# A change to a kernel

A Trainium2 kernel in raw Bass. Each change is traced through the code before it is run; then its result is given, and at the end why.

## The inputs

From the reference program:

~~~python
D_MODEL = 1024
BATCH = 1
SEQ = 128
DEPTH = 2
DEC_BATCH = 1
DEC_SEQ = 512
PAST_LEN = 128
GRID_W = 64
N_EVEN = (DEPTH + 1) // 2
N_ODD = DEPTH // 2
CHUNK = 128
Q_BLOCK = 128
EPS = 1e-6
RET_HEADS = 8
RET_DK = 64
RET_DV = 128
RET_Q = RET_HEADS * RET_DK
RET_V = RET_HEADS * RET_DV
SSM_D_INNER = 1024
SSM_HEADDIM = 64
SSM_HEADS = SSM_D_INNER // SSM_HEADDIM
SSM_GROUPS = 4
SSM_RATIO = SSM_HEADS // SSM_GROUPS
SSM_STATE = 128
SSM_XBC = SSM_D_INNER + 2 * SSM_GROUPS * SSM_STATE
HYB_IN = 2 * RET_Q + 2 * RET_V + SSM_D_INNER + SSM_XBC + SSM_HEADS
HYB_MIX = RET_V + SSM_D_INNER
ATT_HEADS = 16
ATT_KV_HEADS = 4
ATT_RATIO = ATT_HEADS // ATT_KV_HEADS
ATT_HD = 64
ATT_QKV = (ATT_HEADS + 2 * ATT_KV_HEADS) * ATT_HD
ROT_FREQS = ATT_HD // 4
ROPE_BASE = 10000.0
FFN_HIDDEN = 2816
kernel_name = 'hybrid_retention_ssd_gqa_prefix_dit_step'
~~~

The reference program's inputs, by name, type and shape:

~~~text
x_prompt: float32 [1, 128, 1024]
x_sample: float32 [1, 512, 1024]
state_ret: float32 [1, 1, 2, 8, 64, 128]
state_ssm: float32 [1, 1, 2, 16, 128, 64]
cache_attn_k: float32 [1, 1, 128, 4, 64]
cache_attn_v: float32 [1, 1, 128, 4, 64]
c: float32 [1, 1024]
c_ctx: float32 [1024]
w_mod: float32 [2, 1024, 6144]
b_mod: float32 [2, 6144]
norm_mix: float32 [2, 1024]
norm_ffn: float32 [2, 1024]
ffn_w_up: float32 [2, 1024, 5632]
ffn_conv_w: float32 [2, 3, 5632]
ffn_conv_b: float32 [2, 5632]
ffn_w_down: float32 [2, 2816, 1024]
hyb_w_in: float32 [1, 1024, 6160]
hyb_w_out: float32 [1, 2048, 1024]
ret_log_decay: float32 [1, 2, 8]
ret_gn_gain: float32 [1, 1024]
ssm_conv_w: float32 [1, 3, 2048]
ssm_conv_b: float32 [1, 2048]
ssm_a_log: float32 [1, 2, 16]
ssm_dt_bias: float32 [1, 2, 16]
ssm_d: float32 [1, 2, 16]
ssm_norm_gain: float32 [1, 1024]
attn_w_qkv: float32 [1, 1024, 1536]
attn_q_gain: float32 [1, 64]
attn_k_gain: float32 [1, 64]
attn_w_o: float32 [1, 1024, 1024]
~~~

## The kernel

This version passes the check below. Parts that the changes do not touch are left out, as marked.

~~~python
import concourse.bass as bass
from concourse import mybir
from contextlib import ExitStack
D_MODEL, SEQ, DEC, PAST = 1024, 128, 512, 128
KT = D_MODEL // 128
FFN = 2816
FT = FFN // 128
PARTS = [8, 7, 7]
FIRST = [0, 8, 15]
NCH = 5
TOK = 644
HALF = TOK // 2
# ... lines 13 to 16 left out
SH, SG, SR, SN, SP_ = 16, 4, 4, 128, 64
AH, AG, AR, AD = 16, 4, 4, 64
EPS = 1e-6
UNIT = 1024
RAW = 4
C_ID, C_TRIF, C_TRIB, C_NEGF, C_NEGB, C_IJF, C_IJB, C_ONES, C_ID2 = [128 * n for n in range(9)]
C_COMB = C_ID2 + 64
C_SIGN = C_COMB + 2
C_RPOS = C_SIGN + 1
C_EPS = C_RPOS + 4
C_ALL = C_EPS + 1
def constants():
# ... lines 29 to 31 left out
    c[:, C_ID:C_ID + 128] = j == i
    c[:, C_TRIF:C_TRIF + 128] = j <= i
    c[:, C_TRIB:C_TRIB + 128] = j >= i
    c[:, C_NEGF:C_NEGF + 128] = np.where(j <= i, 0, -1e30)
    c[:, C_NEGB:C_NEGB + 128] = np.where(j >= i, 0, -1e30)
    c[:, C_IJF:C_IJF + 128] = np.maximum(i - j, 0)
# ... lines 38 to 44 stand in the diff
    n = np.arange(128)
    for k, v in enumerate((n + 1, 128 - n, 127 - n, n)):
        c[:, C_RPOS + k] = v
    c[:, C_EPS] = EPS
    return c
# ... lines 50 to 58 left out
def build(nc, a, o):
# ... lines 60 to 62 left out
    ADD, SUB, MUL, MAX, MIN = ALU.add, ALU.subtract, ALU.mult, ALU.max, ALU.min
    class Stage:
        pass
    stages, order = {}, []
    def stage(name, K, M, src, fm=True):
        s = Stage()
        s.name, s.K, s.M, s.src, s.fm = name, K, M, src, fm
        s.u0 = sum(t.M for t in order)
        s.f0 = sum(t.M for t in order if t.fm)
        stages[name] = s
        order.append(s)
    hyb = a["hyb_in"]
    stage("modA", KT, 2 * KT, a["w_modA"], fm=False)
    stage("dt", KT, 1, hyb[0:1])
    stage("xs", KT, 8, hyb[1:9])
    stage("bc", KT, 8, hyb[9:17])
# ... lines 79 to 84 left out
    def ffn_stages(l):
        for n, (first, K) in enumerate(zip(FIRST, PARTS)):
# ... lines 87 to 93 left out
    KOF = [s.K for s in order for _ in range(s.M)]
    UNITS = len(KOF)
    tp_base, tpf_base, n, full = {}, {}, 0, 0
    for name, uses in (("norm00", 1), ("xs", 8), ("da", 1), ("b0", 1), ("cumT", 1), ("b", 3), ("G01", 2), ("G2", 1),
                       ("Y0", 1), ("G3", 1), ("Y", 7), ("k", 4), ("v", 8), ("normS", 1), ("retT", 8), ("norm01", 1),
                       ("norm10", 1), ("qkv", 12), ("att", AG * NCH * AR), ("norm11", 1)):
        tp_base[name], tpf_base[name] = n, full
# ... lines 101 to 103 left out
    with ctx:
        sems = {}
        def S(name):
            if name not in sems:
                sems[name] = ctx.enter_context(nc.semaphore(name))
            return sems[name]
        def sb(name, shape, dt=F32):
            return ctx.enter_context(nc.sbuf_tensor(name, shape, dt))
        cst = sb("cst", [128, C_ALL])
        ident = cst[:, C_ID:C_ID + 128]
        tri = [cst[:, C_TRIF:C_TRIF + 128], cst[:, C_TRIB:C_TRIB + 128]]
        ones = cst[:, C_ONES:C_ONES + 128]
        eps = cst[:, C_EPS:C_EPS + 1]
        x = sb("x", [128, KT, TOK])
        raw = sb("raw", [128, RAW, UNIT])
# ... lines 119 to 127 stand in the diff
        gains = sb("gains", [128, 2, 2, KT, 2])
        ssmgain, gngain = sb("ssmgain", [128, KT]), sb("gngain", [128, KT])
        fconv, sconv = sb("fconv", [128, 2, 2 * FT, 4]), sb("sconv", [128, 16, 4])
        ident_r = sb("ident_r", [128, 128], F32R)
        id2_r, nid2_r = sb("id2_r", [128, 64], F32R), sb("nid2_r", [128, 64], F32R)
        neg_r = sb("neg_r", [128, 2, 128], F32R)
        mv, rsd = sb("mv", [128, RH, NCH, 2]), sb("rsd", [128, RH, NCH])
        ssq, rs = sb("ssq", [128, TOK]), sb("rs", [128, 2, NCH])
        hf2 = sb("hf2", [128, 2, TOK])
        u_sb, t_sb = sb("u_sb", [128, 2, TOK]), sb("t_sb", [128, 2, TOK])
        sq, tn = u_sb, t_sb
        dtp = sb("dtp", [128, 3])
        lrow, lpair = sb("lrow", [128, 16]), sb("lpair", [128, 2, 4])
        drow, dsum = sb("drow", [128, 2, SH]), sb("dsum", [128, SH])
        qkgain = sb("qkgain", [128, 2, 64])
        H_BYTES = 2 * KT * TOK * 4
        h_hi, h_lo = sb("h_hi", [128, KT, TOK], F32R), sb("h_lo", [128, KT, TOK], F32R)
        H0 = nc.sbuf_base - H_BYTES
        A0 = nc.sbuf_base
        arena = sb("arena", [128, (nc.sbuf_bytes_remaining - 64) // 4])
        A_BYTES = (arena.shape[1]) * 4
        class Region:
            def __init__(self, at, size):
                self.at, self.end = at, at + size
            def __call__(self, name, shape, dt=F32):
# ... lines 153 to 156 left out
                assert self.at + n <= self.end, (name, self.at + n - self.end)
                t = nc.alloc_sbuf_tensor_at(name, shape, dt, offset=self.at)
                self.at += n
                return t
        A = Region(A0, A_BYTES)
        xsy = A("xsy", [128, KT, TOK])
        mark = A.at
# ... lines 164 to 169 left out
        s0 = A("s0", [128, 2, SH, 64])
        early = A.at
# ... lines 172 to 187 left out
        mtmp = [nc.alloc_sbuf_tensor_at(f"mtmp{n}", [128, 2, 512], F32, offset=at) for n, at in enumerate((cond_at, modrow_at))]
        A = Region(mark, A0 + A_BYTES - mark)
# ... lines 190 to 206 left out
        A = Region(A0, A_BYTES)
# ... lines 208 to 211 left out
        mark = A.at
# ... lines 213 to 226 left out
        A = Region(A0, A_BYTES)
# ... lines 228 to 233 left out
        B6, B7 = flat[:, 3072:3584], flat[:, 3584:4096]
# ... lines 235 to 240 left out
        def for_units(eng, s, body, step=4, peel=0, look=2):
            n = 0
            while step * (n + 1) <= s.M and all(
# ... lines 244 to 248 left out
            if n:
                for r in range(step * peel):
                    body(r, 0)
                with eng.Fori(peel, n) as j:
                    for r in range(step):
# ... lines 254 to 270 stand in the diff
        def dve_split(dve, b, j=0):
# ... lines 272 to 278 stand in the diff
            for n, (w, v) in enumerate(((w_hi, X[0]), (w_hi, X[1]), (w_lo, X[0]))):
                for hh in range(2):
                    last = pe.matmul(pj(f)[:, hh, :], w[:, i % 2, k * 128:(k + 1) * 128], v[:, k, hh * HALF:(hh + 1) * HALF],
                                     start=(k == 0 and n == 0), stop=(k == s.K - 1 and n == 2))
# ... lines 283 to 289 stand in the diff
                last = pe_tile(pe, s, r, k, b, f, X)
            last.then_inc(S("pe_unit"), 1)
# ... lines 292 to 298 stand in the diff
                pe.wait_ge(S(ready[0]), ready[1] + k + 1)
                for s, r in units:
                    last = pe_tile(pe, s, r, k, s.u0 + r, s.f0 + r, X)
                    if k == s.K - 1:
                        last.then_inc(S("pe_unit"), 1)
        def evac_wait(eng, s, r, j, step=4):
            eng.wait_ge(S("pe_unit"), s.u0 + r + 1 + step * j)
# ... lines 306 to 309 left out
                if (f + 1 - q) // 2:
                    eng.wait_ge(S(f"pj_read{q}"), (f + 1 - q) // 2)
        def tp_free(pe, t):
            pe.wait_ge(S("tp_read"), t)
        def tp_full(eng, t):
# ... lines 315 to 355 stand in the diff
        PARTS_OF = {"modA": (0, 16, ((0, 0),)), "modB": (16, 40, ((0, 1),)), "modC": (40, 48, ()),
                    "modD": (48, 96, ((1, 0), (1, 1)))}
        def macc(q):
            if q < QA:
                return (maccA, hf2)[q % 2][:, :, 0:512]
            return maccB[:, (q - QA) % 5, :, :]
        def sp_half(sp, i):
            for k in range(2):
                h = 2 * i + k
                if h >= 2:
                    sp.wait_ge(S("mod_mac"), 2 * (h - 1))
                sp.dma_start(mrawA[:, k, :], a["w_modB"][i:i + 1, :, k * 512:(k + 1) * 512].rearrange("a p n -> (a p) n")
                             ).then_inc(S(f"ld_half{k}"), 16)
        def dve_mod_unit(dve, i):
            q, r = i // 4, i % 4
            if r == 0 and q >= 2:
                dve.wait_ge(S("mod_cols"), MA // 4 + q - 1)
            for k in range(2):
                dve.wait_ge(S(f"ld_half{k}"), 16 * (i + 1))
                for g in range(2):
                    n = 4 * i + 2 * k + g
                    c, acc = csil[:, 2 * r + k, g:g + 1], macc(q)[:, g, :]
# ... lines 378 to 383 left out
        def pool_mod_unit(pool, m):
            n, q, r = m - 4 * QA, m // 4, m % 4
            acc = macc(q)
            if r == 0 and q >= QA + 5:
                pool.wait_ge(S("mod_cols"), MA // 4 + q - 4)
            pool.wait_ge(S(f"ld_mod{m % 2}"), 16 * (n // 2 + 1))
            for k in range(2):
# ... lines 391 to 394 left out
                for g in range(2):
                    ins = pool.tensor_scalar(acc[:, g, :] if first else mtmp[k][:, g, :], w, csil[:, 2 * r + k, g:g + 1], 1.0, MUL, MUL)
# ... lines 397 to 403 left out
        def pe_mod_sum(pe, q):
# ... lines 405 to 409 left out
            for c in range(4):
                for g in range(2):
                    at = COLS0 + 8 * (MA // 4 + q) + 2 * c + g
                    last = pe.matmul(B7[:, at:at + 1], acc[:, g, c * 128:(c + 1) * 128], ones[:, 0:1], start=True, stop=True)
            last.then_inc(S("mod_cols"), 1)
        def sp_mod(sp, m):
            n = m - 4 * QA
            if n >= 2:
                sp.wait_ge(S("mod_add"), 2 * (n - 1))
            sp.dma_start(mrawB[:, m % 2, :], a["w_modB"][m:m + 1].rearrange("a p n -> (a p) n")).then_inc(S(f"ld_mod{m % 2}"), 16)
        def dve_mod(dve, name, cols):
            t0, t1, parts = PARTS_OF[name]
            n = {"modA": 0, "modB": 2, "modC": 4, "modD": 5}[name]
            dve.wait_ge(S("mod_cols"), cols)
            src = B7[:, COLS0 + 2 * t0:COLS0 + 2 * t1].rearrange("p (m g) -> p m g", g=2)
            dve.tensor_tensor(ALL_MODS[:, t0:t1, :], src,
                              ALL_BIAS[:, t0:t1].unsqueeze(2).to_broadcast([128, t1 - t0, 2]), ADD).then_inc(S("mod"), 1)
            dve.wait_ge(S("mod"), n + 1)
            for l, w in parts:
                part = modT[:, l, (3 * w + 1) * KT:(3 * w + 2) * KT, :]
                ins = dve.scalar_tensor_tensor(gains[:, l, w, :, :], part, 1.0,
                                               norms[:, l, w, :].unsqueeze(2).to_broadcast([128, KT, 2]), ADD, MUL)
# ... lines 432 to 436 left out
        NORMS = ["norm00", "normS", "norm01", "norm10", "norm11"]
        APPLIED = ["norm00", "normS", "retT", "norm01", "norm10", "norm11"]
        BY_RSTD = [p for p in APPLIED if p != "retT"]
        def act_square(act, name, k, src_k, ready=None):
            n = KT * NORMS.index(name) + k
            if ready:
                act.wait_ge(*ready)
            if n >= 2:
                act.wait_ge(S("sq_add"), n - 1)
            act.activation(sq[:, k % 2, :], src_k, ACT.Square).then_inc(S("sq"), 1)
# ... lines 447 to 456 left out
        def pe_ms(pe, name, use):
            pe.wait_ge(S("sq_add"), KT * (NORMS.index(name) + 1))
            tp_free(pe, use)
            for c in range(NCH):
                last = pe.matmul(MS[:, c:c + 1], ssq[:, chunk(c)], ones[:, 0:1], start=True, stop=True)
            last.then_inc(S("ms"), 1)
        def pe_norm(pe, name):
            pe_ms(pe, name, tp_base[name])
            pe_spread(pe, name)
        def pe_spread(pe, name):
            pe.wait_ge(S("rstd"), NORMS.index(name) + 1)
            tp_free(pe, tp_base[name])
            for c in range(NCH):
                last = pe.matmul(TP[:, c, :], rs[:, 1, c:c + 1].to_broadcast([128, 128]), ident, start=True, stop=True)
            last.then_inc(S("tp_full"), 1)
        def act_root(act, name):
            act.wait_ge(S("ms"), NORMS.index(name) + 1)
            act.activation(rs[:, 0, :], MS, ACT.Sqrt, bias=eps, scale=1.0 / D_MODEL).then_inc(S("root"), 1)
# ... lines 475 to 505 left out
        def act_apply(act, name, shift=None):
            m0 = KT * BY_RSTD.index(name)
            for k in range(KT):
                act.wait_ge(S("tn"), m0 + k + 1)
                for g, ((c0, c1), at) in enumerate(GROUPS):
                    if shift is None:
                        ins = act.activation(h_hi[:, k, c0:c1], tn[:, k % 2, c0:c1], ACT.Copy)
# ... lines 513 to 517 left out
        def act_conv_in(act, s, r, j, cw):
# ... lines 519 to 521 left out
            act.activation(two(u_sb[:, r % 2, :]), pj(s.f0 + r), ACT.Copy).then_inc(S("cv_u"), 1)
            act.activation(two(t_sb[:, r % 2, :]), pj(s.f0 + r), ACT.Identity, bias=cw[:, r + 4 * j, 3:4] if isinstance(j, int) else cw[:, ds(r + 4 * j, 1), 3],
                           scale=cw[:, r + 4 * j, 1:2] if isinstance(j, int) else cw[:, ds(r + 4 * j, 1), 1]).then_inc(tp_read(s, r), 1)
        def dve_conv(dve, s, r, j, cw):
            c, p, f = s.c0 + r, r % 2, s.f0 + r
            def w(n):
                return cw[:, r + 4 * j, n:n + 1] if isinstance(j, int) else cw[:, ds(r + 4 * j, 1), n]
# ... lines 529 to 535 left out
        for name in ["xs", "bc"] + [f"up{l}{n}" for l in range(2) for n in range(3)]:
            stages[name].c0 = c
            c += stages[name].M
        c = 0
        for name in [f"up{l}{n}" for l in range(2) for n in range(3)]:
            stages[name].p0 = c
            c += stages[name].M // 2
        def pe_T(pe, name, i, src, ready):
            pe.wait_ge(*ready)
            tp_free(pe, tp_base[name] + i)
            for c in range(NCH):
                last = pe.transpose(TP[:, c, :], src[:, chunk(c)], ident)
# ... lines 548 to 559 left out
        def act_out_stage(act, s, norm=None):
            for r in range(s.M):
                evac_wait(act, s, r, 0)
                act_split(act, s.u0 + r + 2)
                if norm:
                    f = s.f0 + r
                    act_square(act, norm, r, x[:, r, :], (tp_read(s, r), f // 2 + 1))
        def dve_out_stage(dve, s, gate, norm=None, units=None):
            all_read(dve, s.f0)
            for r in range(s.M):
# ... lines 570 to 575 left out
            if norm:
                dve_add_square(dve, norm, s.M - 1)
        def pe_stage(pe, s, X, ready=None):
            if ready and ready[0] == "h_ready" and s.name != "wo_ret":
                pe_first(pe, ((s, 0), (s, 1)), X, ready)
            elif ready:
                pe_first(pe, ((s, 0),), X, ready)
                pe_unit(pe, s, 1, 0, X)
            with pe.Fori(1 if ready else 0, s.M // 2) as j:
                for r in range(2):
                    pe_unit(pe, s, r, j, X)
        def act_up(act, s, l):
            cw = fconv[:, l, 2 * FIRST[s.part]:2 * (FIRST[s.part] + PARTS[s.part]), :]
            def body(r, j):
                evac_wait(act, s, r, j)
                act_split(act, s.u0 + r + 2, j)
                p = s.p0 + r // 2
                act_conv_in(act, s, r, j, cw)
                if r % 2:
# ... lines 595 to 597 left out
                    act.activation(tile(hid_hi, r // 2 + 2 * j), hf2[:, 0, :], ACT.Copy).then_inc(S("hid_hi"), 1)
            for_units(act, s, body)
        def dve_up(dve, s, l):
            cw = fconv[:, l, 2 * FIRST[s.part]:2 * (FIRST[s.part] + PARTS[s.part]), :]
            def body(r, j):
                dve_split(dve, s.u0 + r + 2, j)
                dve_conv(dve, s, r, j, cw)
                if r % 2:
# ... lines 606 to 608 left out
                    dve.tensor_tensor(hf2[:, 0, :], t_sb[:, 0, :], t_sb[:, 1, :], MUL).then_inc(S("hid_mul"), 1)
                    dve.wait_ge(S("hid_hi"), p + 1 + 2 * j)
                    dve.tensor_tensor(tile(hid_lo, r // 2 + 2 * j), hf2[:, 0, :],
                                      tile(hid_hi, r // 2 + 2 * j).bitcast(F32), SUB).then_inc(S("hid_ready"), 1)
            for_units(dve, s, body)
# ... lines 614 to 631 stand in the diff
            dve.tensor_tensor(dtp[:, 2:3], dtp[:, 1:2], cst[:, C_SIGN:C_SIGN + 1], MUL).then_inc(S("set"), 1)
            dve.tensor_tensor(dsum[:, :], drow[:, 0, :], drow[:, 1, :], ADD).then_inc(S("set"), 1)
        def act_dt(act):
            s = stages["dt"]
            evac_wait(act, s, 0, 0)
            act_split(act, s.u0 + 2)
            act.wait_ge(S("ld_small"), 16 * N_SMALL)
            act.activation(two(da1[:, :]), pj(s.f0), ACT.Identity, bias=dtp[:, 0:1]).then_inc(tp_read(s, 0), 1)
            act.wait_ge(S("da"), 1)
            act.activation(da2[:, :], da2[:, :], ACT.Exp).then_inc(S("da_e"), 1)
            act.wait_ge(S("da_e"), 1)
            act.activation(sT[:, 0, :], da2[:, :], ACT.Ln, bias=1.0).then_inc(S("da_e"), 1)
        def dve_dt(dve):
# ... lines 645 to 656 left out
            step(dve.scalar_tensor_tensor(sT[:, 1, :], sT[:, 1, :], -1.0, da2[:, :], ADD, SUB))
            step(dve.tensor_tensor(da1[:, :], da1[:, :], sT[:, 0, :], ADD))
            step(dve.tensor_tensor(da1[:, :], da1[:, :], sT[:, 1, :], SUB))
            dve.wait_ge(S("set"), 6)
            step(dve.tensor_scalar(daT[:, :], da1[:, :], dtp[:, 2:3], None, MUL))
            assert n[0] == 7
# ... lines 663 to 667 left out
        def tp_at(use):
            return tp_base[use[0]] + use[1]
# ... lines 670 to 679 left out
        def pe_cum(pe):
            pe.wait_ge(S("tp_read"), tp_base["da"] + 1)
# ... lines 682 to 686 left out
            tp_free(pe, tp_base["cumT"])
# ... lines 688 to 692 left out
        def pe_ssd_in(pe):
            xs_, bc = stages["xs"], stages["bc"]
            pe_first(pe, ((stages["dt"], 0),), H, hready("norm00"))
            for r in range(8):
                pe_unit(pe, xs_, r, 0, H)
                if r >= 2:
                    pe_T(pe, "xs", r - 2, sT[:, r % 2, :], (S("silu"), r - 1))
            for r in range(8):
                pe_unit(pe, bc, r, 0, H)
                if r < 2:
                    pe_T(pe, "xs", 6 + r, sT[:, r, :], (S("silu"), 7 + r))
                elif r == 2:
                    pe_T(pe, "da", 0, daT[:, :], (S("da"), 7))
                    pe_bT(pe, 0)
                elif r == 3:
                    pe_cum(pe)
                elif r < 7:
# ... lines 710 to 712 left out
        def act_G(act, g):
            tp_full(act, tp_at(GU[g]))
            act.activation(bcT[:, g, 0:640].rearrange("p (c t) -> p c t", c=NCH), TP, ACT.Copy).then_inc(S("tp_read"), 1)
        def act_cum(act):
            act.wait_ge(S("cum"), 1)
            act.activation(ecum[:, :, :, :], CUM, ACT.Exp)
            act.activation(etot[:, :, 0, :], TOT[:, 1:4, 0, :], ACT.Exp)
            for k in range(3):
                ins = act.activation(etot[:, k, 1, :], TOT[:, 4 - k, 1, :], ACT.Exp)
            ins.then_inc(S("cum_e"), 1)
            act.wait_ge(S("cum_d"), 1)
            act.activation(wdt[:, :, :, :], wdt[:, :, :, :], ACT.Exp).then_inc(S("cum_e"), 1)
            tp_full(act, tpf_base["cumT"])
            act.activation(cum_r[0:64, :, :], TP[0:64, :, :], ACT.Copy).then_inc(S("cum_e"), 1)
        def act_ssd_in(act):
            for name in ("xs", "bc"):
# ... lines 729 to 746 left out
        def dve_cum(dve):
# ... lines 748 to 751 left out
            dve.tensor_tensor(wdt[:, :, :, :], wdt[:, :, :, :], CUM, SUB).then_inc(S("cum_d"), 1)
# ... lines 753 to 755 left out
            dve.tensor_tensor(cum_r[64:128, :, :], TP[0:64, :, :], cum_r[0:64, :, :].bitcast(F32), SUB).then_inc(S("tp_read"), 1)
# ... lines 757 to 778 left out
        def pe_decay(pe, p, i):
# ... lines 780 to 783 left out
            def pick(r, d):
                row = 32 * d + 2 * p + r
# ... lines 786 to 844 left out
        def pe_ssd(pe):
# ... lines 846 to 848 left out
            pe.wait_ge(S("tp_read"), tp_base["cumT"] + 1)
            pe.wait_ge(S("set"), 4)
            pe.wait_ge(S("ld_s0"), 16)
# ... lines 852 to 868 left out
        def act_ssd(act):
            act.wait_ge(S("cum_d"), 2)
            act_G(act, 1)
            for p in range(PAIRS + 1):
                if p < PAIRS:
                    g, at = p // 2, 2 * (p % 2)
# ... lines 875 to 879 left out
                    act.activation(sout[:, g % 2, :, at:at + 2, :].rearrange("p d h v -> p d (h v)"), KVP[:, 3, :, :],
                                   ACT.Copy).then_inc(S("ssd_so"), 1)
                    act_decay(act, p, 3)
                if p:
                    tp_full(act, tp_at(yuse(p - 1)))
                    act.activation(xsy[:, p - 1, 0:128], TP[:, 0, :], ACT.Copy)
                    act.activation(xsy[:, p - 1, 130:642].rearrange("p (c t) -> p c t", c=4), TP[:, 1:5, :],
                                   ACT.Copy).then_inc(S("tp_read"), 1)
                if p < PAIRS:
                    act_decay(act, p, 4)
                    if p % 2:
                        act.wait_ge(S("ssd_so"), p + 1)
                        act.dma_start(o["s_ssm"][:, :, 4 * g:4 * g + 4, :], sout[:, g % 2, :, :, :]).then_inc(S(f"st_ssm{g % 2}"), 16)
                if p < 2:
                    act_G(act, 2 + p)
        def dve_ssd(dve):
            dve.wait_ge(S("ld_s0"), 16)
# ... lines 897 to 932 left out
        def pool_ssd(pool):
            pool.wait_ge(S("tp_read"), tp_base["cumT"] + 1)
            pool.wait_ge(S("cum_d"), 2)
            pool.wait_ge(S("set"), 6)
            for p in range(PAIRS):
# ... lines 938 to 946 left out
                for d in range(2):
                    at = 32 * d + 2 * p
# ... lines 949 to 1018 left out
        def act_ret_in(act):
            for name in ("qk", "v", "g"):
# ... lines 1021 to 1023 left out
                for r in range(8):
                    evac_wait(act, s, r, 0)
                    act_split(act, s.u0 + r + 2)
                    src = pj(s.f0 + r)
# ... lines 1028 to 1054 left out
        def act_ret_setup(act):
            act.wait_ge(S("pe_unit"), stages["wo_ssm"].u0 + 8)
# ... lines 1057 to 1062 left out
            act.activation(rtot[:, :, :], lpair[:, :, :], ACT.Exp, scale=128.0).then_inc(S("ret_set"), 1)
# ... lines 1064 to 1070 left out
        def pe_ret(pe):
            all_read(pe, stages["wo_ssm"].f0 + 8)
            pe.wait_ge(S("tp_read"), tp_base["normS"] + 1)
# ... lines 1074 to 1110 left out
        def act_ret(act):
            act.wait_ge(S("tp_read"), tp_base["v"] + 8)
            act.wait_ge(S("ret_set"), 2)
            act.wait_ge(S("h_ready"), KT * (APPLIED.index("normS") + 1))
            with act.Fori(0, 4) as p:
# ... lines 1116 to 1119 left out
                for e in range(2):
                    act.wait_ge(S("ret_y"), 2 * p + e + 1)
                    act.activation(yret[:, :, ds(p * 256 + e * 128, 128)],
                                   flat[:, 1024 * e:1024 * e + 640].rearrange("p (c t) -> p c t", c=NCH),
                                   ACT.Copy).then_inc(S("ret_yc"), 1)
# ... lines 1125 to 1164 left out
        def act_ret_out(act):
# ... lines 1166 to 1168 left out
            for k in range(KT):
                act.wait_ge(S("tp_read"), tp_base["retT"] + k + 1)
                act.activation(h_hi[:, k, :], gT[:, k, :], ACT.Copy).then_inc(S("h_hi"), 1)
        def dve_ret_out(dve):
# ... lines 1173 to 1176 left out
            for k in range(KT + 2):
# ... lines 1178 to 1188 left out
                if k >= 2:
                    dve.wait_ge(S("h_hi"), n0 + k - 1)
                    dve.tensor_tensor(h_lo[:, k - 2, :], gT[:, k - 2, :], h_hi[:, k - 2, :].bitcast(F32), SUB).then_inc(S("h_ready"), 1)
# ... lines 1192 to 1201 left out
        def pool_tables(pool):
            pool.wait_ge(S("ld_small"), 16 * N_SMALL)
# ... lines 1204 to 1218 left out
        def pool_rope(pool):
            pool.wait_ge(S("tab"), 2)
            for m, i in enumerate(CHAIN):
                tab = tabk if i < 2 else tabq
                pool.wait_ge(S("tp_read"), tp_base["qkv"] + i + 1)
# ... lines 1224 to 1294 left out
        def act_qkv(act):
# ... lines 1296 to 1305 left out
            act.activation(K2h[:, :, 1, :], kpast[:, :, :], ACT.Copy).then_inc(S("kp_hi"), 1)
            for i, (name, r) in enumerate(QKV):
# ... lines 1308 to 1312 left out
                act.activation(two(sT3[:, i % 2, :]), pj(s.f0 + r), ACT.Copy).then_inc(tp_read(s, r), 1)
# ... lines 1314 to 1321 left out
                if i == 5:
                    act.wait_ge(S("tp_read"), tp_base["qkv"] + 4)
# ... lines 1324 to 1327 left out
        def dve_qkv(dve):
# ... lines 1329 to 1347 left out
            dve.tensor_tensor(K2l[:, :, 1, :], kpast[:, :, :], K2h[:, :, 1, :].bitcast(F32), SUB).then_inc(S("kp_lo"), 1)
# ... lines 1349 to 1370 left out
        def pe_att(pe):
# ... lines 1372 to 1394 left out
            def values(u, part):
# ... lines 1396 to 1402 left out
                for b in range(b0 + p0, min(b0 + p1, b1)):
                    v = vpast[:, g * AD:(g + 1) * AD] if b == 1 else vtok[:, max(b - 1, 0), g * AD:(g + 1) * AD]
                    for par in range(2):
                        last = pe.matmul((B6, B7)[u % 2][64 * par:64 * par + 64, 0:256].rearrange("p (m t) -> p m t", m=2), v,
# ... lines 1407 to 1416 left out
            pe.wait_ge(S("tp_read"), tp_base["qkv"] + 4)
# ... lines 1418 to 1425 left out
        def act_att(act):
            t0, f0 = tp_base["att"], tpf_base["att"]
            def probs(n):
# ... lines 1429 to 1431 left out
                act.activation(Pr[n % 3][:, 0:width(place(n)[1])], score(n), ACT.Exp, bias=nmax[:, n % 4:n % 4 + 1],
                               accum_out=psum_[:, n % 4:n % 4 + 1]).then_inc(S("at_e"), 1)
            def put(n):
# ... lines 1435 to 1439 left out
                act.activation(PT[:, u % 2, 0:nb, r, :], TP[:, 0:nb, :], ACT.Copy).then_inc(S("tp_read"), 1)
            def out(u):
                g, c, _ = place(AR * u)
                act.wait_ge(S("at_o"), u + 1)
                act.activation(h_hi[:, 2 * g:2 * g + 2, chunk(c)], (B6, B7)[u % 2][:, 0:256].rearrange("p (m t) -> p m t", m=2),
                               ACT.Copy).then_inc(S("at_hi"), 1)
# ... lines 1446 to 1458 left out
        def dve_att(dve):
            t0, f0 = tp_base["att"], tpf_base["att"]
# ... lines 1461 to 1473 left out
            def out(u):
                g, c, _ = place(AR * u)
                dve.wait_ge(S("at_hi"), u + 1)
                dve.tensor_tensor(h_lo[:, 2 * g:2 * g + 2, chunk(c)], (B6, B7)[u % 2][:, 0:256].rearrange("p (m t) -> p m t", m=2),
                                  h_hi[:, 2 * g:2 * g + 2, chunk(c)].bitcast(F32), SUB).then_inc(S("at_lo"), 1)
            dve.wait_ge(S("pe_unit"), stages["q"].u0 + 8)
            for h in H:
                for at in EMPTY:
                    ins = dve.memset(h[:, :, at:at + 2].bitcast(F32), 0.0)
# ... lines 1483 to 1500 left out
            for n in range(N_ATT):
                w = width(place(n)[1])
                pool.wait_ge(S("at_r"), n + 1)
                pool.tensor_scalar(Pr[n % 3][:, 0:w], Pr[n % 3][:, 0:w], prs[:, n % 4:n % 4 + 1], 1.0, MUL, MUL).then_inc(S("at_p"), 1)
        def gate(l, part):
# ... lines 1506 to 1528 stand in the diff
                        b = s.u0 + r - stages["qk"].u0
                        if b - 3 == i and i < 4 * QA:
                            if i == 0:
                                sp.wait_ge(S("ssd_t"), SH)
                            sp_half(sp, i)
                            i += 1
                        late = s.u0 + r - stages["wo_ret"].u0 - 4
                        if late == 0:
                            sp.wait_ge(S("ret_y"), RH)
                            sp.wait_ge(S("ret_kv"), 4)
                        if late >= 0 and late % 5 != 4 and m < 80:
                            sp_mod(sp, m)
                            m += 1
                    continue
                if s.name == "kv":
                    assert m == 80
                    sp.wait_ge(S("mod_cols"), 24)
                    sp.wait_ge(S("h_ready"), KT * (APPLIED.index("retT") + 1))
                    sp.dma_start(rope[:, :, :, :], a["rope"]).then_inc(S("ld_rope"), 16)
                    sp.dma_start(kpast[:, :, :], a["k_past"]).then_inc(S("ld_kpast"), 16)
                    sp.wait_ge(S("hid_ready"), FT)
                    sp.dma_start(vpast[:, :], a["v_past"]).then_inc(S("ld_vpast"), 16)
                if s.M // 4 >= 2:
                    for r in range(4):
                        sp_unit(sp, s, r, 0)
                    with sp.Fori(1, s.M // 4) as j:
                        for r in range(4):
                            sp_unit(sp, s, r, j)
                    rest = s.M // 4 * 4
                else:
                    rest = 0
                for r in range(rest, s.M):
                    sp_unit(sp, s, r, 0)
            all_read(sp, order[-1].f0 + 8)
            sp.dma_start(o["y"], x[:, :, :]).then_inc(S("st_y"), 16)
            sp.wait_ge(S("st_y"), 16)
        @block.scalar
# ... lines 1566 to 1579 stand in the diff
            act_ssd_in(act)
            act_ssd(act)
            act_z(act)
            act.wait_ge(S("st_ssm0"), 32)
            act.wait_ge(S("st_ssm1"), 32)
# ... lines 1585 to 1595 left out
            act_root(act, "norm01")
# ... lines 1597 to 1600 left out
            act_root(act, "norm10")
# ... lines 1602 to 1605 left out
            act_root(act, "norm11")
            act_apply(act, "norm11", gate(1, 3))
            act.wait_ge(S("st_k"), 32)
            act.wait_ge(S("st_v"), 16)
            for n in range(3):
                act_up(act, stages[f"up1{n}"], 1)
# ... lines 1612 to 1623 stand in the diff
            dve_dt(dve)
            dve_ssd_in(dve)
            dve_ssd(dve)
            dve_z(dve)
            dve_ret_in(dve)
            dve.wait_ge(S("pe_unit"), stages["g"].u0 + 8)
            dve_apply(dve, "normS", xsy, lambda k, g: ssmgain[:, k:k + 1], None)
            dve_mod(dve, "modB", MA // 4 + 6)
            dve_out_stage(dve, stages["wo_ssm"], gate(0, 2), None, 24)
            dve_ret_setup(dve)
            dve_mod(dve, "modC", MA // 4 + 8)
# ... lines 1635 to 1655 left out
        def _(pool):
            pool.wait_ge(S("csil"), 1)
# ... lines 1658 to 1661 left out
            pool.wait_ge(S("mod_cols"), MA // 4 + QA)
            for m in range(4 * QA, 80):
                pool_mod_unit(pool, m)
            pool_tables(pool)
            pool_rope(pool)
# ... lines 1667 to 1674 stand in the diff
            pe_z(pe)
            pe_ret_in(pe)
            pe_spread(pe, "normS")
            pe_mod_sum(pe, 5)
            pe_stage(pe, stages["wo_ssm"], H, hready("normS"))
# ... lines 1680 to 1682 left out
            pe_norm(pe, "norm01")
# ... lines 1684 to 1691 left out
            pe_norm(pe, "norm10")
# ... lines 1693 to 1697 left out
            pe_norm(pe, "norm11")
# ... lines 1699 to 1715 left out
def kernel(x_prompt, x_sample, state_ret, state_ssm, cache_attn_k, cache_attn_v, c, c_ctx,
           w_mod, b_mod, norm_mix, norm_ffn, ffn_w_up, ffn_conv_w, ffn_conv_b, ffn_w_down,
           hyb_w_in, hyb_w_out, ret_log_decay, ret_gn_gain, ssm_conv_w, ssm_conv_b, ssm_a_log,
           ssm_dt_bias, ssm_d, ssm_norm_gain, attn_w_qkv, attn_q_gain, attn_k_gain, attn_w_o):
# ... lines 1720 to 1723 left out
    A = {}
# ... lines 1725 to 1728 left out
    A["cond"] = np.ascontiguousarray(_feat(np.stack([c_ctx, c[0]])).transpose(0, 2, 1))
    A["consts"] = constants()
# ... lines 1731 to 1733 left out
    A["b_mod"] = _feat(b_mod)
    A["norms"] = _feat(np.stack([norm_mix, norm_ffn], 1))
    w = hyb_w_in[0]
    dt = np.zeros((D_MODEL, 128), f32)
    for at in range(0, 128, 32):
        dt[:, at:at + SH] = w[:, 6144:6160]
# ... lines 1740 to 1745 left out
    A["ffn_conv"] = np.ascontiguousarray(fc.transpose(4, 0, 3, 2, 1)).reshape(128, 2, 2 * FT, 4)
    sc = np.concatenate([ssm_conv_w[0], ssm_conv_b], 0).reshape(4, 16, 128)
    A["ssm_conv"] = np.ascontiguousarray(sc.transpose(2, 1, 0))
    A["ssm_gain"] = _feat(ssm_norm_gain[0])
    A["gn_gain"] = _feat(ret_gn_gain[0])
    dp = np.zeros((128, 2), f32)
    for at in range(0, 128, 64):
        for d in range(2):
            dp[at + 32 * d:at + 32 * d + SH, 0] = ssm_dt_bias[0, d]
            if at:
                dp[at + 32 * d:at + 32 * d + SH, 1] = ssm_a_log[0, d]
    A["dt_params"] = dp
    A["decay"] = np.ascontiguousarray(ret_log_decay[0].reshape(16))
    A["decay_pair"] = np.ascontiguousarray(np.repeat(ret_log_decay[0].reshape(2, 4, 2).transpose(2, 0, 1), 64, 0))
    A["ssm_d"] = np.ascontiguousarray(ssm_d[0])
    A["qk_gain"] = np.stack([attn_q_gain[0], attn_k_gain[0]])
# ... lines 1762 to 1768 left out
    A["s_ssm"] = np.ascontiguousarray(state_ssm[0, 0].transpose(2, 0, 1, 3))
# ... lines 1770 to 1786 left out
~~~

## The check

Each version is built for the chip and then run in the instruction-level simulator with its race detector on. The run must end, and the outputs must be finite and agree with the reference within bounds. A version can fail by a data race, a semaphore race, a deadlock, NaN or inf, wrong values, a read of memory that it has not written, or a refusal by the build. The simulator fills memory that was never written with NaN and refuses most reads of bytes that still belong to an earlier tile.

## Change 1, to the kernel above

~~~diff
--- before.py
+++ after.py
@@ -38,7 +38,8 @@
     c[:, C_IJB:C_IJB + 128] = np.maximum(j - i, 0)
     c[:, C_ONES:C_ONES + 128] = 1
     c[:, C_ID2:C_ID2 + 64] = (np.arange(128)[:, None] % 64) == np.arange(64)[None]
-    c[0:4, C_COMB:C_COMB + 2] = np.array([[1, 0], [0, 1], [1, 0], [0, 1]])
+    for r in range(0, 128, 32):
+        c[r:r + 2, C_COMB:C_COMB + 2] = np.eye(2)
     for r in (0, 32):
         c[r:r + SH, C_SIGN] = 1
         c[64 + r:64 + r + SH, C_SIGN] = -1
@@ -119,9 +120,9 @@
         w_hi, w_lo = sb("w_hi", [128, 2, UNIT], F32R), sb("w_lo", [128, 2, UNIT], F32R)
         cond, csil = sb("cond", [128, KT, 2]), sb("csil", [128, KT, 2])
         cond_at = nc.sbuf_base
-        cond_r = sb("cond_r", [128, KT, 128], F32R)
+        cond_r = sb("cond_r", [128, KT, 128])
         modrow_at = nc.sbuf_base
-        modrow = sb("modrow", [4, 2, 512])
+        modrow = sb("modrow", [128, 2, 512])
         modT = sb("modT", [128, 2, 48, 2])
         bmod = sb("bmod", [128, 2, 48])
         norms = sb("norms", [128, 2, 2, KT])
@@ -254,17 +255,20 @@
                         body(r, j)
             for r in range(step * n, s.M):
                 body(r, 0)
+        MA = stages["modA"].M
         def sp_unit(sp, s, r, j):
             b = s.u0 + r
-            if b >= RAW or not isinstance(j, int):
-                sp.wait_ge(S("w_lo"), b - RAW + 1 + 4 * j)
+            if b >= MA + RAW or not isinstance(j, int):
+                sp.wait_ge(S("w_lo"), b - RAW + 1 - MA + 4 * j)
+            elif b >= RAW:
+                sp.wait_ge(S("pe_unit"), b - RAW + 1)
             sp.dma_start(raw[:, b % RAW, 0:s.K * 128],
                          s.src[ds(r + 4 * j, 1)].rearrange("a p n -> (a p) n")).then_inc(S(f"w_in{b % RAW}"), 16)
         def act_split(act, b, j=0):
             if b >= UNITS:
                 return
             n, i = KOF[b] * 128, b
-            if i >= 2:
+            if i >= MA + 2:
                 act.wait_ge(S("pe_unit"), b - 1 + 4 * j)
             act.wait_ge(S(f"w_in{b % RAW}"), 16 * (b // RAW + 1) + 16 * j)
             act.activation(w_hi[:, i % 2, 0:n], raw[:, b % RAW, 0:n], ACT.Copy).then_inc(S("w_hi"), 1)
@@ -272,7 +276,7 @@
             if b >= UNITS:
                 return
             n, i = KOF[b] * 128, b
-            dve.wait_ge(S("w_hi"), i + 1 + 4 * j)
+            dve.wait_ge(S("w_hi"), i + 1 - MA + 4 * j)
             dve.tensor_tensor(w_lo[:, i % 2, 0:n], raw[:, b % RAW, 0:n], w_hi[:, i % 2, 0:n].bitcast(F32),
                               SUB).then_inc(S("w_lo"), 1)
         def pe_tile(pe, s, r, k, i, f, X):
@@ -283,7 +287,7 @@
             return last
         def pe_unit(pe, s, r, j, X):
             b, f = s.u0 + r, s.f0 + r
-            pe.wait_ge(S("w_lo"), b + 1 + 2 * j)
+            pe.wait_ge(S("w_lo"), b + 1 - MA + 2 * j)
             if f >= 2 or not isinstance(j, int):
                 pe.wait_ge(S(f"pj_read{f % 2}"), f // 2 + j)
             for k in range(s.K):
@@ -292,7 +296,7 @@
         def pe_first(pe, units, X, ready):
             for s, r in units:
                 b, f = s.u0 + r, s.f0 + r
-                pe.wait_ge(S("w_lo"), b + 1)
+                pe.wait_ge(S("w_lo"), b + 1 - MA)
                 if f >= 2:
                     pe.wait_ge(S(f"pj_read{f % 2}"), f // 2)
             for k in range(s.K):
@@ -315,41 +319,60 @@
             eng.wait_ge(S("tp_full"), t + 1)
         H, HID = (h_hi, h_lo), (hid_hi, hid_lo)
         ROWS = flat[:, 1536:2048]
-        MA = stages["modA"].M
         COLS0 = 320
         def pe_mod_unit(pe, m):
             q, r = m // 4, m % 4
             b = stages["modA"].u0 + m
-            pe.wait_ge(S("w_lo"), b + 1)
+            pe.wait_ge(S(f"w_in{b % RAW}"), 16 * (b // RAW + 1))
             if r == 0 and q:
                 pe.wait_ge(S("mod_rows"), q)
             for k in range(2):
-                for n, w in enumerate((w_hi, w_lo)):
-                    last = pe.matmul(ROWS, cond_r[:, 2 * r + k, :], w[:, b % 2, k * 512:(k + 1) * 512],
-                                     start=(r + k + n == 0), stop=(r == 3 and k == 1 and n == 1))
+                kk = 2 * r + k
+                row = 32 * (kk % 4)
+                last = pe.matmul(ROWS[row:row + 32, :], cond_r[:, kk, 0:32], raw[:, b % RAW, k * 512:(k + 1) * 512],
+                                 start=(kk < 4), stop=(kk >= 4))
             last.then_inc(S("pe_unit"), 1)
         def pe_mod_cols(pe, q):
             slot = q % 2
             pe.wait_ge(S("mod_rows"), q + 1)
             for c in range(4):
                 at = COLS0 + 8 * q + 2 * c
-                last = pe.matmul(B7[:, at:at + 2], modrow[0:4, slot, c * 128:(c + 1) * 128],
-                                 cst[0:4, C_COMB:C_COMB + 2], start=True, stop=True)
+                last = pe.matmul(B7[:, at:at + 2], modrow[:, slot, c * 128:(c + 1) * 128],
+                                 cst[:, C_COMB:C_COMB + 2], start=True, stop=True)
             last.then_inc(S("mod_cols"), 1)
         def pe_modA(pe):
+            pe.wait_ge(S("cond"), 2)
             for m in range(MA):
                 pe_mod_unit(pe, m)
+                if m == 5:
+                    pe.wait_ge(S("ld_cst"), 16)
                 if m % 4 == 1 and m > 4:
                     pe_mod_cols(pe, m // 4 - 1)
+                if m == 8:
+                    pe_ms(pe, "norm00", tp_base["norm00"])
+                if m == 12:
+                    pe_spread(pe, "norm00")
             pe_mod_cols(pe, MA // 4 - 1)
+        def act_rows(act, q):
+            act.wait_ge(S("pe_unit"), 4 * q + 4)
+            if q >= 2:
+                act.wait_ge(S("mod_cols"), q - 1)
+            act.activation(modrow[:, q % 2, :], ROWS, ACT.Copy).then_inc(S("mod_rows"), 1)
         def act_modA(act):
-            for m in range(MA):
-                act_split(act, m + 2)
-                if m % 4 == 3:
-                    act.wait_ge(S("pe_unit"), m + 1)
-                    if m >= 8:
-                        act.wait_ge(S("mod_cols"), m // 4 - 1)
-                    act.activation(modrow[:, m // 4 % 2, :], ROWS[0:4, :], ACT.Copy).then_inc(S("mod_rows"), 1)
+            act.wait_ge(S("ld_x"), 16)
+            for k in range(KT):
+                act_square(act, "norm00", k, x[:, k, :])
+                if k == 5:
+                    act_rows(act, 0)
+            act.wait_ge(S("ld_cst"), 16)
+            act_rows(act, 1)
+            act_root(act, "norm00")
+            act_rows(act, 2)
+            act.wait_ge(S("ld_small"), 16 * N_SMALL)
+            act.activation(dtp[:, 1:2], dtp[:, 1:2], ACT.Exp).then_inc(S("dtp"), 1)
+            act_rows(act, 3)
+            for b in (MA, MA + 1):
+                act_split(act, b)
         ALL_MODS = modT[:, :, :, :].rearrange("p l m g -> p (l m) g")
         ALL_BIAS = bmod[:, :, :].rearrange("p l m -> p (l m)")
         QA = 8
@@ -614,18 +637,17 @@
         for l in range(2):
             for n in range(3):
                 stages[f"up{l}{n}"].part = n
+        def dve_cond(dve):
+            dve.memset(cond_r[:, :, 0:32], 0.0).then_inc(S("cond"), 1)
+            dve.wait_ge(S("csil"), 1)
+            dve.wait_ge(S("cond"), 1)
+            dve.tensor_copy(cond_r[:, :, 0:2], csil[:, :, :]).then_inc(S("cond"), 1)
         def dve_setup(dve):
             dve.wait_ge(S("ld_cst"), 16)
             dve.tensor_copy(ident_r[:, :], ident).then_inc(S("set"), 1)
             dve.tensor_copy(id2_r[:, :], cst[:, C_ID2:C_ID2 + 64]).then_inc(S("set"), 1)
             dve.tensor_scalar(nid2_r[:, :], cst[:, C_ID2:C_ID2 + 64], -1.0, None, MUL).then_inc(S("set"), 1)
             dve.tensor_copy(neg_r[:, :, :], cst[:, C_NEGF:C_NEGF + 256].rearrange("p (d c) -> p d c", d=2)).then_inc(S("set"), 1)
-            dve.memset(cond_r[:, :, :].bitcast(F32), 0.0).then_inc(S("cond"), 1)
-            dve.wait_ge(S("csil"), 1)
-            dve.wait_ge(S("cond"), 1)
-            dve.tensor_copy(cond_r[:, :, 0:2], csil[:, :, :]).then_inc(S("cond"), 1)
-            dve.wait_ge(S("cond"), 2)
-            dve.tensor_tensor(cond_r[:, :, 2:4], csil[:, :, :], cond_r[:, :, 0:2].bitcast(F32), SUB).then_inc(S("cond"), 1)
         def dve_small(dve):
             dve.wait_ge(S("ld_small"), 16 * N_SMALL)
             dve.wait_ge(S("dtp"), 1)
@@ -1506,23 +1528,31 @@
             return lambda k, g: modcol(l, part, k, g)
         def gain(l, w):
             return lambda k, g: gains[:, l, w, k, g:g + 1]
-        N_SMALL = 12
+        N_SMALL = 11
         block = ctx.enter_context(nc.Block())
         @block.sync
         def _(sp):
             sp.dma_start(cond[:, :, :], a["cond"]).then_inc(S("ld_cond"), 16)
-            sp.dma_start(cst[:, :], a["consts"]).then_inc(S("ld_cst"), 16)
-            sp.dma_start(x[:, :, :], a["x"]).then_inc(S("ld_small"), 16)
-            for t, src in ((bmod[:, :, :], "b_mod"), (norms[:, :, :, :], "norms"), (ssmgain[:, :], "ssm_gain"),
-                           (gngain[:, :], "gn_gain"), (fconv[:, :, :, :], "ffn_conv"), (sconv[:, :, :], "ssm_conv"),
-                           (dtp[:, 0:2], "dt_params"), (lpair[:, :, :], "decay_pair")):
-                sp.dma_start(t, a[src]).then_inc(S("ld_small"), 16)
-            sp.dma_start(lrow[:, :], a["decay"].partition_broadcast(128)).then_inc(S("ld_small"), 16)
-            sp.dma_start(drow[:, :, :], a["ssm_d"].partition_broadcast(128)).then_inc(S("ld_small"), 16)
-            sp.dma_start(qkgain[:, :, :], a["qk_gain"].partition_broadcast(128)).then_inc(S("ld_small"), 16)
-            sp.dma_start(s0[:, :, :, :], a["s_ssm"]).then_inc(S("ld_s0"), 16)
+            modA = stages["modA"]
+            small = [(bmod[:, :, :], a["b_mod"]), (norms[:, :, :, :], a["norms"]), (ssmgain[:, :], a["ssm_gain"]),
+                     (gngain[:, :], a["gn_gain"]), (fconv[:, :, :, :], a["ffn_conv"]), (sconv[:, :, :], a["ssm_conv"]),
+                     (dtp[:, 0:2], a["dt_params"]), (lpair[:, :, :], a["decay_pair"]),
+                     (lrow[:, :], a["decay"].partition_broadcast(128)), (drow[:, :, :], a["ssm_d"].partition_broadcast(128)),
+                     (qkgain[:, :, :], a["qk_gain"].partition_broadcast(128))]
+            assert len(small) == N_SMALL
+            for u in range(MA):
+                sp_unit(sp, modA, u, 0)
+                if u == 1:
+                    sp.dma_start(x[:, :, :], a["x"]).then_inc(S("ld_x"), 16)
+                if u == 2:
+                    sp.dma_start(cst[:, :], a["consts"]).then_inc(S("ld_cst"), 16)
+                if 4 <= u < 4 + N_SMALL:
+                    t, src = small[u - 4]
+                    sp.dma_start(t, src).then_inc(S("ld_small"), 16)
             m, i = 4 * QA, 0
-            for s in order:
+            for s in order[1:]:
+                if s.name == "bc":
+                    sp.dma_start(s0[:, :, :, :], a["s_ssm"]).then_inc(S("ld_s0"), 16)
                 if s.name in ("z", "qk", "v", "g", "wo_ssm", "wo_ret") or s.name[:3] in ("up0", "dn0"):
                     for r in range(s.M):
                         sp_unit(sp, s, r, 0)
@@ -1566,14 +1596,6 @@
         def _(act):
             act.wait_ge(S("ld_cond"), 16)
             act.activation(csil[:, :, :], cond[:, :, :], ACT.Silu).then_inc(S("csil"), 1)
-            act.wait_ge(S("ld_cst"), 16)
-            act.wait_ge(S("ld_small"), 16 * N_SMALL)
-            act.activation(dtp[:, 1:2], dtp[:, 1:2], ACT.Exp).then_inc(S("dtp"), 1)
-            for k in range(KT):
-                act_square(act, "norm00", k, x[:, k, :])
-            act_root(act, "norm00")
-            act_split(act, 0)
-            act_split(act, 1)
             act_modA(act)
             act_apply(act, "norm00", gate(0, 0))
             act_dt(act)
@@ -1612,12 +1634,13 @@
                 act_out_stage(act, stages[f"dn1{n}"])
         @block.vector
         def _(dve):
+            dve_cond(dve)
             dve_setup(dve)
-            dve_small(dve)
             for k in range(KT):
                 dve_add_square(dve, "norm00", k)
             dve_rstd(dve, "norm00")
-            for b in range(MA + 2):
+            dve_small(dve)
+            for b in (MA, MA + 1):
                 dve_split(dve, b)
             dve_mod(dve, "modA", MA // 4)
             dve_apply(dve, "norm00", x, gain(0, 0), gate(0, 0))
@@ -1667,8 +1690,6 @@
             pool_att(pool)
         @block.tensor
         def _(pe):
-            pe_norm(pe, "norm00")
-            pe.wait_ge(S("cond"), 3)
             pe_modA(pe)
             pe_ssd_in(pe)
             pe_ssd(pe)
~~~

### Trace

1. The hunks in order.
   - `C_COMB` becomes a 2x2 identity at rows 0, 32, 64 and 96.
   - `cond_r` becomes plain F32, and `modrow` grows from 4 to 128 partitions.
   - `MA` moves up. `sp_unit`, `act_split`, `dve_split`, `pe_unit` and `pe_first` shift their `w_lo`/`w_hi` counts by MA = 16.
   - `pe_mod_unit` reads `raw` directly and writes four 32-partition groups of ROWS. `pe_mod_cols` contracts 128 partitions.
   - `pe_modA` takes in norm00's two PE parts. `act_rows` is new, `act_modA` is rewritten, and `dve_cond` is split from `dve_setup`.
   - SP reorders its loads: `ld_x` is new, `N_SMALL` is 11, and s0 moves before "bc". The engine preludes are rearranged.

2. `C_COMB` and the arithmetic. For unit r and half k, `kk = 2*r + k` and `row = 32*(kk % 4)`. Hence kk 0,1 (r=0) go to rows 0,32; kk 2,3 to 64,96; kk 4,5 to 0,32; kk 6,7 to 64,96. Each group holds two of the eight K tiles. Stationary columns 0:2 are `csil` and 2:32 are zeros, so rows 2..31 of each group are finite zeros. `pe_mod_cols` multiplies all 128 rows by the identities, which sums the four partial products per condition. The result is the same sum as before, now in fp32, with no lo correction needed.

3. Do the interleaved groups destroy each other's written bits? `start=(kk < 4)` fires once per quadrant per q, and `stop=(kk >= 4)` closes it. The Trainium skill's PSUM page states that `first_mm` clears the 2 KiB bank only on the quadrants written, and that groups in different quadrants are independent. ROWS is `flat[:, 1536:2048]`, exactly bank 3. Every partition is written before ACT reads all 128. This closes.

4. Are the operands legal? Stationary `cond_r[:, kk, 0:32]` and moving `raw[:, slot, 512]` are both F32, the output is 512 fp32, and its start partition is 0, 32, 64 or 96. The skill's TensorE page allows column tiles at those starts with M=32. `modrow` and `COMB` both start at partition 0 with K=128. Legal.

5. Space and overlap. `cond_r` stays 4096 bytes per partition and `modrow` stays 2*512*4 = 4096, since fewer partitions reserved the same bytes. `mtmp` is laid over both. Pool waits `mod_cols >= MA // 4 + QA` before `pool_mod_unit`, which follows PE's reads of both buffers. No growth.

6. First writers. `dve_cond` memsets 0:32 (cond 1), waits csil and cond 1, then copies 0:2 (cond 2). PE waits `cond >= 2`. Columns 32..127 are never read. PE no longer waits for cond 3, and no printed waiter for 3 remains.

7. The raw ring. SP units 0..3 need no wait. Unit 4 waits `pe_unit >= 1`, unit 15 waits 12, unit 16 (dt, slot 0) waits 13, meaning unit 12 has been read, and unit 19 waits 16. Unit 20 waits `w_lo >= 20-4+1-16 = 1`, which is unit 16's split. DVE's split waited on `w_hi`, so ACT's read is covered too. The xs loop at j=1, r=0 is unit 21 and waits `-2 + 4 = 2`, unit 17's split. The negative constant is no new form: the modA loop had `-3 + 4*j`.

8. The split counts. ACT splits 16 and 17 with no `pe_unit` wait, as the first writers of the two w_hi slots. Their waits are `w_in0 >= 80` and `w_in1 >= 80`, the fifth load of each slot. b=18 waits `pe_unit >= 17`. DVE waits `w_hi >= 1, 2`. PE unit 16 waits `w_lo >= 1`, and b=25 (bc) waits 10. The counts match one increment per split. A w_lo overwrite at b=18 is ordered through w_hi, since ACT waited on pe_unit.

9. Can the new interleaving deadlock?
   - PE units 0..3 run, and unit 4 waits `mod_rows >= 1`. ACT does squares 0..5, then `act_rows(0)`, needing pe_unit 4. Squares need `sq_add`, which DVE gives after `ld_cst`; SP issues cst at u=2, before any wait.
   - Unit 5 runs, then cols(0). Unit 8 needs mod_rows 2; ACT finishes squares 6,7 and rows(1) on pe_unit 8.
   - `pe_ms` after unit 8 waits sq_add 8, already on the way. ACT's root follows rows(1) and waits ms 1.
   - Unit 12 needs mod_rows 3. rows(2) waits pe_unit 12 and mod_cols 1, given at m=5. `pe_spread` after unit 12 waits rstd, and `dve_rstd` precedes `dve_small` on DVE.
   - ACT then waits `16 * 11` on ld_small. The last small load follows sp_unit 14, which waits pe_unit 11. rows(3) waits pe_unit 16 and mod_cols 2. cols(3) waits mod_rows 4. Every chain ends.

10. Slot reuse of `modrow`. rows(2) rewrites slot 0 after mod_cols 1, which is cols(0). rows(3) rewrites slot 1 after mod_cols 2, which is cols(1), issued after m=9. ROWS is rewritten by unit 4q only after `mod_rows >= q`. Bank 3 may be reused by projections after modA, but cols(3) made PE wait for the last ROWS copy.

11. Does ACT's read of MS collide with PE's writes to bank 3 or 7 now that units go on after `pe_ms`? MS's definition is left out. `pe_ms` guards it with `tp_free`, which places it with the TP accumulator rather than ROWS or B7. TP is rewritten by `pe_spread` only after rstd, which follows the root. Nothing printed shows a conflict.

12. Waits that left with removed blocks. x was covered by ld_small. Now ACT waits ld_x, and DVE's first x read in `dve_apply` follows its sq waits, hence ACT's. PE reads `ones`, `ident` and COMB only after its new `ld_cst` wait at m=5. ACT reads eps after its own `ld_cst`. DVE reads bmod and norms in `dve_mod` after `dve_small`. ACT waits ld_small before dtp and sconv. The `set` order stays setup, then small.

13. s0 is issued before bc's loads. `pe_ssd` and `dve_ssd` each wait `ld_s0 >= 16`, and SP reaches bc on weight-ring progress alone. `small` has 11 entries and u runs 4..14, so all are issued. `order[1:]` drops exactly modA.

14. Weighing: the riskiest new access is the direct matmul read of `raw` under the refill ring, closed by `pe_unit >= b - RAW + 1`. Next is the quadrant-wise accumulation, closed by the per-quadrant clear. The one remainder is the unseen bank of MS. The forecast is that the version passes.

Verdict before the run: it passes the check (chance of passing: 82 in 100).

### Result

The version failed with a data race.

~~~text
RaceCondition: Single-core race (core 0)
WRITE(raw) without proper synchronization with prior op READ(raw) which is DVE instruction #19, but this WRITE is only synchronized with DVE instructions through #18. The current op is SDMA packets on HWDGE queue of SP (qSPDynamicHW) engines 0,1,2,3,4,5,6,7,8,9,10,11,12,13,14,15 (#35 on engine 0).
Prior Instruction I-3839 : DVE TensorTensor wait:S[w_hi]>=2 out=[dt.float32r@w_lo_set+1024:[[2048, 128], [1, 1024]]] in=[dt.float32@raw_set+1024:[[4096, 128], [1, 1024]], dt.float32@w_hi_set+1024:[[2048, 128], [1, 1024]]] op=AluOpType.subtract  update:S[w_lo]++1
Current Instruction I-170 :  SP DMACopy wait:S[pe_unit]>=14 out=[dt.float32@raw_set+1024:[[4096, 128], [1, 1024]]] in=[dt.float32@in_hyb_in_set+655360:[[1024, 128], [1, 1024]]] queue=qSPDynamicHW mode=Copy oob_is_err=True cce_op=AluOpType.bypass single_packet=False ant_dge_precooked=True  update:S[w_in1]+=16
~~~

## Trying a fix

The message has an SP load of raw's slot 1 synchronized only through DVE #18, while DVE #19, the split that raises `w_lo` after `w_hi>=2`, still reads that slot: unit 17. Source offset 655360 is 5 * 131072, `hyb[5]`, so the load is unit 21, xs with r=0 and j=1. Step 7 expected `w_lo >= 2`; the message shows `pe_unit>=14`, that is 17 - 4 + 1. So the one-trip `sp.Fori(1, 2)` evidently passes a plain int, and `if b >= MA + RAW or not isinstance(j, int):` tests b=17 against 20 without `4 * j`. The added `elif` takes it. Units 22 and 23 (b=18, 19) slip likewise. The test must count the true unit, `b + 4 * j`; the printed `w_lo` formula then supplies 2, 3 and 4.

~~~diff
--- before.py
+++ after.py
@@ -259,5 +259,5 @@
         def sp_unit(sp, s, r, j):
             b = s.u0 + r
-            if b >= MA + RAW or not isinstance(j, int):
+            if not isinstance(j, int) or b + 4 * j >= MA + RAW:
                 sp.wait_ge(S("w_lo"), b - RAW + 1 - MA + 4 * j)
             elif b >= RAW:
~~~

Units 21, 22 and 23 now wait for `w_lo` 2, 3 and 4, the splits of 17, 18 and 19, so DVE's and ACT's reads of the slots are covered. With j=0 nothing changes: units 16 to 19 still wait on `pe_unit` 13 to 16. No deadlock arises, since those splits need only earlier loads. The remaining risk is a second fault behind this one, in the shifted counts or in a left-out line. Chance of passing: 84 in 100.

The patched version passed the check.

The run bears out the cause: with only the branch test changed, the check passes. The patch cures the fault and gives up none of the change (not run on a chip). The forecast's "those splits need only earlier loads" is false: `act_split` also makes units 18 and 19 wait for `pe_unit` 17 and 18. `act_split` tests `i >= MA + 2` without `4 * j` too, but its only printed call with a `j`, in `act_up`, starts past b = 18; the body of `act_ssd_in`, which handles "xs", is left out.

## Why change 1 failed

A load into a ring slot must wait for the slot's last reader. Before the change, `b >= RAW` sent every looped load after modA's to the `w_lo` wait. The Trainium skill's DMA page says DMA engines do not wait on semaphores; the issuing sequencer does. A chip can be harmed (not run): unit 18's split waits for `pe_unit` 17, unit 22's load into its slot only for 15, and SP's earlier waits reach only `pe_unit` 16 and `w_lo` 1.

The trace in hindsight. Step 7 went wrong at "The xs loop at j=1, r=0 is unit 21 and waits `-2 + 4 = 2`". It had the right unit and the right needed value, but took the `w_lo` branch without evaluating its condition. With the base b = 17, that branch is taken only if the loop's `j` fails `isinstance(j, int)`.

Two printed things argued against relying on that. Stage "xs" has M = 8, so its loop covers only j = 1. And `cw[:, r + 4 * j, 3:4] if isinstance(j, int)` multiplies an integer `j` by 4, which is pointless if an integer `j` is always 0. The patched version tests `b + 4 * j`, so either form of `j` reaches the wait that step 7 computed.

Step 14 inherits the error. Its closure by `pe_unit >= b - RAW + 1` is right for the matmul reads of `raw`, which only modA's units make, but it names the bank of MS as the one remainder, while the split reads of units 17 to 19 were open. The counts in step 8 stand. Step 1 is wrong to list `act_split` among the shifted `w_lo`/`w_hi` counts: the change moves only its threshold, to `i >= MA + 2`.

To carry over. When a change splits a ring's wait by a unit threshold, evaluate the branch condition with the base index and each form of the loop index, including a plain nonzero integer from a one-trip loop, before computing the wait value.
